# A change to a kernel

A Trainium2 kernel in raw Bass. Each change is traced through the code before it is run; then its result is given, and at the end why.

## The inputs

From the reference program:

~~~python
D_MODEL = 1024
BATCH = 1
SEQ = 512
DEPTH = 1
DEC_BATCH = 8
DEC_SEQ = 4
PAST_LEN = 4096
PAGE_SIZE = 128
D_MIX = D_MODEL
D_POOL = D_MIX // 2
D_CONV = D_MIX - D_POOL
POOL_WINDOWS = (2, 4, 8, 16)
N_POOL_GROUPS = len(POOL_WINDOWS)
POOL_GROUP = D_POOL // N_POOL_GROUPS
POOL_STATE = max(POOL_WINDOWS) - 1
N_CONV_HEADS = 8
CONV_W = 3
CONV_STATE = CONV_W - 1
D_IN = D_POOL + 3 * D_CONV
N_EXPERTS = 32
TOP_K = 4
D_FF = D_MODEL
SWIGLU_LIMIT = 7.0
SWIGLU_ALPHA = 1.702
MOE_BLOCK = 128
EPS = 1e-5
kernel_name = "hybrid_pool_shortconv_moe_adaln_step"
_drawn_inputs = setup_inputs
def setup_inputs(seed: int = 0) -> dict:
    key = jax.random.key(seed)
    ks = jax.random.split(key, 26)
    f32 = jnp.float32
    nrm = lambda k, shape, s: (jax.random.normal(k, shape, f32) * s)
    L = DEPTH
    return {
        "x_prompt": nrm(ks[0], (BATCH, SEQ, D_MODEL), 1.0),
        "x_sample": nrm(ks[1], (DEC_BATCH, DEC_SEQ, D_MODEL), 1.0),
        "state_pool": nrm(ks[2], (L, DEC_BATCH, POOL_STATE, D_POOL), 1.0),
        "state_conv": nrm(ks[3], (L, DEC_BATCH, CONV_STATE, D_CONV), 1.0),
        "c_prompt": nrm(ks[4], (BATCH, D_MODEL), 1.0),
        "c_sample": nrm(ks[5], (DEC_BATCH, D_MODEL), 1.0),
        "norm1": 1.0 + nrm(ks[6], (L, D_MODEL), 0.02),
        "norm2": 1.0 + nrm(ks[7], (L, D_MODEL), 0.02),
        "w_ada": nrm(ks[8], (L, D_MODEL, 6 * D_MODEL), 0.5 * D_MODEL ** -0.5),
        "b_ada": nrm(ks[9], (L, 6 * D_MODEL), 0.02),
        "w_in": nrm(ks[10], (L, D_MODEL, D_IN), D_MODEL ** -0.5),
        "w_pool": nrm(ks[11], (L, N_POOL_GROUPS, POOL_GROUP, POOL_GROUP), POOL_GROUP ** -0.5),
        "pool_scale": 1.0 + nrm(ks[12], (L, D_POOL), 0.1),
        "w_conv": nrm(ks[13], (L, CONV_W, D_CONV), CONV_W ** -0.5),
        "w_out": nrm(ks[14], (L, D_MIX, D_MODEL), D_MIX ** -0.5),
        "w_router": nrm(ks[15], (L, D_MODEL, N_EXPERTS), D_MODEL ** -0.5),
        "b_router": nrm(ks[16], (L, N_EXPERTS), 0.01),
        "w_gate": nrm(ks[17], (L, N_EXPERTS, D_MODEL, D_FF), D_MODEL ** -0.5),
        "b_gate": nrm(ks[18], (L, N_EXPERTS, D_FF), 0.02),
        "w_up": nrm(ks[19], (L, N_EXPERTS, D_MODEL, D_FF), D_MODEL ** -0.5),
        "b_up": nrm(ks[20], (L, N_EXPERTS, D_FF), 0.02),
        "w_down": nrm(ks[21], (L, N_EXPERTS, D_FF, D_MODEL), D_FF ** -0.5),
        "b_down": nrm(ks[22], (L, N_EXPERTS, D_MODEL), 0.02),
        "final_norm": 1.0 + nrm(ks[23], (D_MODEL,), 0.02),
    }
def setup_inputs(seed=0):
    import zlib
    import numpy as np
    out = dict(_drawn_inputs(seed))
    spreads = {}
    factors = {'norm2': 3.49,
     'b_router': 5.018,
     'b_gate': 8.0,
     'b_up': 8.0,
     'b_down': 28.159,
     'final_norm': 8.446}
    for name, (base, spread) in spreads.items():
        noise = np.random.default_rng([zlib.crc32(name.encode()), seed]).standard_normal(out[name].shape)
        drawn = base * np.exp(spread * noise) if base else spread * noise
        out[name] = __import__('jax').numpy.asarray(drawn.astype(out[name].dtype))
    for name, factor in factors.items():
        out[name] = (out[name] * factor).astype(out[name].dtype)
    return out
~~~

## The kernel

This version passes the check below. Parts that the changes do not touch are left out, as marked.

~~~python
import math
from contextlib import ExitStack
import concourse.bass as bass
from concourse import mybir
ALU = mybir.AluOpType
ACT = mybir.ActivationFunctionType
AX = mybir.AxisListType
F32 = mybir.dt.float32
F32R = mybir.dt.float32r
BF16 = mybir.dt.bfloat16
I32 = mybir.dt.int32
U32 = mybir.dt.uint32
P = 128
D = 1024
KT = D // P
SEQ = 512
DEC_B, DEC_T = 8, 4
NS = DEC_B * DEC_T
PT = SEQ // P
TT = PT + 1
NTOK = SEQ + NS
NC = 1 + DEC_B
# ... lines 23 to 27 left out
E = 32
TOPK = 4
# ... lines 30 to 43 left out
TB = 32
SB = 3
CAP = SB * TB
MAX_OV = TOPK * NTOK // (CAP + 1)
Q = 4
QW = D // Q
PARTS = 6
SH1, SC1, G1, SH2, SC2, G2 = range(PARTS)
CPAD = P // Q
# ... lines 53 to 55 left out
LATE = 2
VALS = 6
def hybrid_step(nc, x_prompt, x_sample, state_pool, state_conv, c_prompt, c_sample, norm1, norm2,
# ... lines 59 to 62 left out
    y_dram = nc.dram_tensor("expert_rows", (ROWS, D), F32).ap()
    mod_dram = nc.dram_tensor("mod_rows", (3, NS + 1, D), F32).ap()
    top = ExitStack()
    with top:
        def sem(name):
            return top.enter_context(nc.semaphore(name))
        def keep(name, shape, dt=F32):
            return top.enter_context(nc.sbuf_tensor(name, shape, dt))
        psum = top.enter_context(nc.psum_tensor("acc", [P, 8, HALF], F32))
# ... lines 72 to 79 left out
        x_sb = keep("x_sb", [P, TT, D])
# ... lines 81 to 106 left out
        sel_4 = keep("sel_4", [P, TB])
# ... lines 108 to 177 left out
        lg = [acc_y[0:NS if t == PT else P, t % 2, t // 2 * E:(t // 2 + 1) * E] for t in range(TT)]
        rank_ps = acc_y[:, 0, PT * E:(PT + TT) * E].rearrange("p (t e) -> p t e", e=E)
        cnt_ps = acc_y[:, 0, (PT + TT) * E:(PT + TT + 1) * E]
# ... lines 181 to 188 left out
        pool_step = sem("pool_step")
# ... lines 190 to 274 left out
        POOL_STEPS = 28 + SB + 2 * Q
        CONSTS = 21
        def norm_rows(t):
            return P if t < PT else NS
        block = top.enter_context(nc.Block())
        @block.sync
        def _(sp):
            sp.dma_start(c_rows[0:1, :], c_prompt).then_inc(c_loaded, 16)
            sp.dma_start(c_rows[1:NC, :], c_sample).then_inc(c_loaded, 16)
            sp.dma_start(x_sb[:, 0:PT, :], x_prompt[0].rearrange("(t p) d -> p t d", p=P)).then_inc(x_loaded, 16)
            sp.dma_start(x_sb[0:NS, PT, :], x_sample.rearrange("b t d -> (b t) d")).then_inc(x_loaded, 16)
# ... lines 286 to 306 left out
            sp.wait_ge(x1_ready, PT)
# ... lines 308 to 311 left out
        def _(pool):
            def step(ins):
                step.n += 1
                ins.then_inc(pool_step, 1)
                pool.wait_ge(pool_step, step.n)
# ... lines 317 to 333 left out
            step(pool.affine_select(out=sel_4[:, :], in_=sel_4[:, :], compare_op=ALU.is_ge, fill=0.0, base=0,
                                    pattern=[[-TOPK, TB]], channel_multiplier=1))
            step(pool.affine_select(out=sel_4[:, :], in_=sel_4[:, :], compare_op=ALU.is_ge, fill=0.0, base=TOPK - 1,
                                    pattern=[[TOPK, TB]], channel_multiplier=-1))
# ... lines 338 to 363 left out
            for b in range(SB):
                v = sel_r[:, b, :].rearrange("r (q s) -> r q s", q=Q)
                step(pool.affine_select(out=v, in_=v, compare_op=ALU.is_equal, fill=0.0, base=-TB * b,
                                        pattern=[[0, Q], [-1, TB]], channel_multiplier=1))
            for q in range(Q):
                lo_, hi_ = q * TB, (q + 1) * TB
                step(pool.memset(q_col[lo_:hi_, :], float(q)))
                step(pool.iota(slot_no[lo_:hi_, :], pattern=[[TB, SB]], base=0, channel_multiplier=1,
# ... lines 372 to 375 left out
            assert step.n == POOL_STEPS, step.n
# ... lines 377 to 379 left out
            for i, (p, dst, dst_s) in enumerate(((G1, g1_bc[:, :], g1_bc_s[:, :]),
# ... lines 381 to 385 left out
                for q in range(Q):
                    lo_, cols_ = q * CPAD, slice(p * QW, (p + 1) * QW)
                    pool.dma_start(mod_dram[i, NS:NS + 1, q * QW:(q + 1) * QW], mod[lo_:lo_ + 1, cols_])                        .then_inc(mod_out, 16)
                    pool.dma_start(mod_dram[i, 0:NS, q * QW:(q + 1) * QW].rearrange("(s t) n -> s t n", t=DEC_T),
                                   mod[lo_ + 1:lo_ + NC, cols_].unsqueeze(1).to_broadcast([DEC_B, DEC_T, QW]))                        .then_inc(mod_out, 16)
# ... lines 391 to 401 left out
        def _(act):
# ... lines 403 to 408 left out
            def norm_row(rows_, nrm, loaded):
                for q in range(Q):
                    lo_, hi_ = q * CPAD, q * CPAD + NC
                    act.dma_start(rows_[lo_:hi_, :], nrm[0, q * QW:(q + 1) * QW].partition_broadcast(NC)).then_inc(loaded, 16)
            act.wait_ge(rows_cleared, 4)
            for q in range(Q):
                lo_, hi_ = q * CPAD, q * CPAD + NC
                act.dma_start(mod[lo_:hi_, :].rearrange("p (a n) -> p a n", n=QW),
# ... lines 417 to 425 left out
            def square(t, done):
# ... lines 427 to 429 left out
                act.activation(junk[0:r, :], x_sb[0:r, t, :], ACT.Square,
# ... lines 431 to 481 left out
            act.wait_ge(pool_step, POOL_STEPS)
            for dram in (y_dram,):
                rows_ = dram.rearrange("(p r) n -> p r n", p=P)
                act.dma_start(rows_, zeros[:, :].unsqueeze(1).to_broadcast([P, rows_.shape[1], D]))\
# ... lines 486 to 512 left out
            for t in range(TT):
# ... lines 514 to 526 left out
                if t == PT:
# ... lines 528 to 532 left out
                if t == PT:
# ... lines 534 to 539 left out
        def _(dve):
# ... lines 541 to 557 left out
            def normalise(t, scale_, shift_):
# ... lines 559 to 563 left out
                step(dve.scalar_tensor_tensor(out=h, in0=x_sb[0:r, t, :], scalar=rstd[0:r, t:t + 1],
# ... lines 565 to 569 left out
            def unit_rows(t):
# ... lines 571 to 573 left out
                dve.tensor_scalar(h_row[t % 2][0:r, :], x_sb[0:r, t, :], rstd[0:r, t:t + 1], None, ALU.mult)\
# ... lines 575 to 676 left out
            for t in range(TT):
                r = norm_rows(t)
                if t == 2:
                    dve.wait_ge(pool_step, POOL_STEPS)
                    dve.wait_ge(pm_ready, 2 * GR)
                    step(dve.memset(onehot[:, PT, :, :], 0.0))
                    step(dve.memset(mask_bf[:, PT, :], 0.0))
                if 2 <= t < PT:
                    best(t - 2)
                dve.wait_ge(mix_done, t + 1)
                g1 = (g1_bc if t < PT else g1_bc_s)[0:r, :]
# ... lines 688 to 692 left out
                if t < PT:
# ... lines 694 to 701 left out
                dve.tensor_tensor(x_sb[0:r, t, :], x_sb[0:r, t, :], h, ALU.add).then_inc(x1_ready, 1)
                if t == PT:
                    best(PT - 2)
# ... lines 705 to 709 left out
                sc = a2_bc if t < PT else a2_bc_s
                normalise(t, sc[0:r, 0, :], sc[0:r, 1, :])
            best(PT - 1)
            best(PT)
            dve.sem_inc(mask_ready, 1)
        @block.tensor
        def _(pe):
# ... lines 717 to 745 left out
            pe.wait_ge(pool_step, 2)
# ... lines 747 to 784 left out
            def project(k):
                w = chunk("in", k)
                for f in (2 * k, 2 * k + 1):
# ... lines 788 to 790 left out
                    elif f >= 3 * GR + 2:
                        pe.wait_ge(conv_ready, f - 3 * GR - 1)
                        pe.wait_ge(conv_s_ready, f - 3 * GR - 1)
                    elif f >= 2:
                        pe.wait_ge(z_evac, 2 * (f - 1))
                    for b, (lo_, hi_) in enumerate(((0, PH), (PH, NTOK))):
                        for j in range(KT):
# ... lines 798 to 801 left out
                            mm = pe.matmul(zt[f % 2][:, b, 0:hi_ - lo_], w[:, j, (f % 2) * P:(f % 2 + 1) * P],
                                           h_t[:, j, lo_:hi_], start=(j == 0), stop=(j == KT - 1))
# ... lines 804 to 822 left out
            def mix(t):
# ... lines 824 to 828 left out
                for j in list(range(GR, 2 * GR)) + list(range(GR)):
# ... lines 830 to 834 left out
                    if t == PT:
# ... lines 836 to 884 left out
            pe.wait_ge(x1_ready, PT)
# ... lines 886 to 916 left out
        with ExitStack() as experts:
# ... lines 918 to 921 left out
            ht = sb("ht", [P, SB, KT, TB])
            at_ = sb("at", [P, SB, KT, TB])
# ... lines 924 to 928 left out
            spread_gu = sb("spread_gu", [P, 2, KT, TB])
            bias_gu = sb("bias_gu", [P, 2, CW])
            spread_d = sb("spread_d", [P, KT, TB])
# ... lines 932 to 943 left out
            ov_incl = sb("ov_incl", [P, E])
            g2_q = sb("g2_q", [P, CW])
            weight = sb("weight", [P, SB, CW])
            g2_bc_s = sb("g2_bc_s", [NS, D])
            fn_bc = sb("fn_bc", [P, D])
            picked.insert(0, sb("picked0", [P, TOPK, D]))
            made = picked[0][:, :, :].rearrange("p k d -> p (k d)")
            pick = made[:, 0:TT * TOPK * E].rearrange("p (t k e) -> p t k e", k=TOPK, e=E)
            ov_cmp = made[:, 0:MAX_OV * E].rearrange("p (j e) -> p j e", e=E)
            made_at = MAX_OV * E
            PAIRS = TT * TOPK
            pair_slot = made[:, made_at:made_at + PAIRS * CAP // 2].bitcast(BF16).rearrange("p (n r) -> p n r", r=CAP)
            made_at += PAIRS * CAP // 2
            pair_val = made[:, made_at:made_at + PAIRS * VALS * E // 2].bitcast(BF16)\
                .rearrange("p (n c e) -> p n c e", c=VALS, e=E)
            made_at += PAIRS * VALS * E // 2
            def small(n_, rows_=P):
                return made[0:rows_, made_at:made_at + n_ * E].rearrange("p (n e) -> p n e", e=E)
            rank_vals = small(VALS, CAP)
            made_at += VALS * E
            rank_rows = small(3, CAP)
            made_at += 3 * E
            past = small(SB)
            made_at += SB * E
            slot_gate = small(SB)
            assert made_at + SB * E <= TOPK * D
            fin_ss = sb("fin_ss", [P, TT])
            fin_rstd = sb("fin_rstd", [P, TT])
            warm = sb("warm", [P, 1])
            mm_done = sem("mm_done")
            route_step = sem("route_step")
            shifted = sem("shifted")
            exp_done = sem("exp_done")
            member_ready = sem("member_ready")
            id_done = sem("id_done")
            id_ready = sem("id_ready")
            pairs_ready = sem("pairs_ready")
            table_mm = sem("table_mm")
            table_copied = sem("table_copied")
            rows_by_rank = sem("rows_by_rank")
            table_spread = sem("table_spread")
            table_ready = sem("table_ready")
            row_gathered = sem("row_gathered")
            g2_spread = sem("g2_spread")
            g2_copied = sem("g2_copied")
            ov_listed = sem("ov_listed")
            fn_loaded = sem("fn_loaded")
# ... lines 991 to 996 stand in the diff
            rows_summed = sem("rows_summed")
            tile_done = sem("tile_done")
            s_weighted = sem("s_weighted")
            apart = sem("apart")
            x2_ready = sem("x2_ready")
            fin_set = sem("fin_set")
            fin_sq = sem("fin_sq")
            fin_sqrt = sem("fin_sqrt")
            out_ready = sem("out_ready")
            out_stored = sem("out_stored")
            warmed = sem("warmed")
            ht_ready = sem("ht_ready")
            bias_gu_ready = sem("bias_gu_ready")
            bias_d_ready = sem("bias_d_ready")
            g_read = sem("g_read")
            g_clipped = sem("g_clipped")
            sig_done = sem("sig_done")
            glu_done = sem("glu_done")
            u_read = sem("u_read")
            act_ready = sem("act_ready")
            at_ready = sem("at_ready")
            y_added = sem("y_added")
            y_scaled = sem("y_scaled")
            y_idx_ready = sem("y_idx_ready")
            rows_filled = sem("rows_filled")
            y_stored = sem("y_stored")
            def flat(t):
                return t.rearrange("p b n -> p (b n)")
            gu_ps = [psum[:, b, :] for b in range(SB)]
            g_ps = psum[:, 0:SB, 0:CW]
            y_ps, y_ps_last = psum[:, SB:2 * SB, 0:CW], g_ps
            def gu_of(e):
                return [psum[:, SB + b, :] for b in range(SB)] if isinstance(e, int) and e == 0 else gu_ps
            def gate_of(e, m):
                lo_ = SB if isinstance(e, int) and e == 0 else 0
                return psum[:, lo_:lo_ + SB, m * CW:(m + 1) * CW]
            g2_s_ps = tp[:, 1, 0:QW]
            rank_vals_ps = tp[0:CAP, 1, QW:QW + VALS * E].rearrange("r (c e) -> r c e", e=E)
            slot_vals_ps = tp[:, 0, 0:SB * 3 * E].rearrange("p (b c e) -> p b c e", c=3, e=E)
            id_ps = psum[:, 0, 0:2 * SB].rearrange("p (b i) -> p b i", i=2)
            h2_quarter = h2_dram.rearrange("r (q n) -> (r q) n", n=CW)
            y_quarter = y_dram.rearrange("r (q n) -> (r q) n", n=CW)
            def turned(t):
                return t[:, :, :].rearrange("p b (i k) -> p b k i", k=KT)
            ht_second = y_sb[:, :, :].rearrange("p b (k s) -> p b k s", s=TB)
            def ht_of(e):
                return ht_second if isinstance(e, int) and e == 1 else ht
# ... lines 1044 to 1052 left out
            ov_row_id = sb("ov_row_id", [P, 1], U32)
            ov_tok = sb("ov_tok", [P, 1])
            four = sb("ov_four", [P, 1])
            ov_gate = sb("ov_gate", [P, 1])
            rel = sb("ov_rel", [P, TT, 1])
            row_rank = sb("ov_row_rank", [P, 1])
            past_end = sb("ov_past_end", [P, 1])
            ov_chain = sem("ov_chain")
            ov_cleared = sem("ov_cleared")
            ov_member_ready = sem("ov_member_ready")
            ov_id_mm = sem("ov_id_mm")
            ov_id = sem("ov_id")
            ov_gathered = sem("ov_gathered")
            ov_oh = sem("ov_oh")
            ov_g2_mm = sem("ov_g2_mm")
            ov_g2 = sem("ov_g2")
            ov_tile = sem("ov_tile")
            ov_row_tp = sem("ov_row_tp")
            ov_ht_ready = sem("ov_ht_ready")
            ov_mm = sem("ov_mm")
            ov_bias_in = sem("ov_bias_in")
            ov_g_clipped = sem("ov_g_clipped")
            ov_sig = sem("ov_sig")
            ov_act_ready = sem("ov_act_ready")
            ov_act_tp = sem("ov_act_tp")
            ov_at_ready = sem("ov_at_ready")
            ov_added = sem("ov_added")
            ov_weighted = sem("ov_weighted")
            ov_scaled = sem("ov_scaled")
            ov_x = sem("ov_x")
            ov_done = sem("ov_done")
            tp_flat, ov_g_ps, ov_u_ps, ov_y_ps = [flat(t[:, :, :]) for t in (tp, acc_g, acc_u, acc_y)]
            def blocks(eng, body, again):
                eng.wait_ge(ov_listed, 1)
                n = eng.value_load(n_ov_i[0:1, 0:1], min_val=0, max_val=MAX_OV)
                with eng.If(n > 0):
                    eng.wait_ge(out_stored, 16 * TT)
                    with eng.Fori(0, MAX_OV) as j:
                        with eng.If(j < n):
                            body(j)
                            eng.wait_ge(ov_done, j + 1)
                            eng.nop(nofuse=True)
                    again()
            picked_at = [picked[0], picked[1]] + [slots(n, 2).rearrange("p (k d) -> p k d", k=TOPK) for n in (0, 4, 6)]
            beside = slots(2, 2)
            tokno = beside[:, 0:NTOK]
            oh = beside[:, NTOK:NTOK + LATE * SB * NTOK].rearrange("p (e b n) -> p e b n", e=LATE, b=SB)
            y_at = [y_sb, u_sb]
# ... lines 1101 to 1107 stand in the diff
            @block.sync
            def _(sp):
                sp.wait_ge(rank_done, 1)
                sp.wait_ge(h2_stored[0], 16 * ((TT + 1) // 2))
                sp.wait_ge(h2_stored[1], 16 * (TT // 2))
                sp.wait_ge(row_gathered, 16 * SB)
                for n in range(XSLOTS - OUT_CH, XSLOTS, 2):
                    sp.wait_ge(*used(DENSE_CH - XSLOTS + n))
                    sp.wait_ge(*used(DENSE_CH - XSLOTS + n + 1))
                    kind, j = PAIR_ORDER[(n - 2 * MCH) // 2]
                    sp.dma_start(as_rows(slots(n, 2)), expert_pair(kind, 1, j)).then_inc(slot_loaded[n], 16)
                sp.dma_start(fn_bc[:, :], final_norm.partition_broadcast(P)).then_inc(fn_loaded, 16)
                def load(i, c):
                    n, s = pos(i, c), slot_at(i, c)
                    kind, j = PAIR_ORDER[c // 2]
                    sp.wait_ge(mm_done, n + 1 - (XSLOTS - 1))
                    sp.dma_start(as_rows(slots(s, 2)), expert_pair(kind, i - (kind == "d"), j))\
                        .then_inc(slot_loaded[s], 16)
                for c in range(XSLOTS - 2 * MCH, NCH, 2):
                    load(1, c)
                with sp.Fori(2, E) as i:
                    for c in range(0, NCH, 2):
                        load(i, c)
                for c in range(2 * MCH, NCH, 2):
                    load(E, c)
                sp.wait_ge(y_stored, 16 * SB * (E - LATE))
                for t in (0, 1, 2, PT, 3):
                    r = norm_rows(t)
                    if t == 1:
                        sp.wait_ge(state_stored, 16 * (2 + DEC_B))
                        sp.wait_ge(state_sent, 16 * (1 + DEC_T))
                    if t == 2:
                        sp.wait_ge(mm_done, pos(E - 1, 2 * MCH - 1) + 1)
                    if t == PT:
                        sp.wait_ge(mm_done, NCH * E - MCH)
                    rows_ = y_dram[TOPK * P * t:TOPK * (P * t + r), :]
                    if t < AHEAD:
                        sp.dma_start(picked_at[t][:, :, :].rearrange("p k d -> p (k d)"),
                                     rows_.rearrange("(p k) d -> p (k d)", k=TOPK)).then_inc(picked_in[t], 16)
                    else:
                        sp.dma_start(picked_at[t][:, 0:r // TB, :], rows_.rearrange("(m p) d -> p m d", p=P))\
                            .then_inc(picked_in[t], 16)
                def results(n):
                    for i, t in enumerate(SEQUENCE):
                        sp.wait_ge(out_ready, n * TT + i + 1)
                        dst = y_prompt[0, t * P:(t + 1) * P, :] if t < PT else y_sample.rearrange("b t d -> (b t) d")
                        sp.dma_start(dst, out_at[t][0:norm_rows(t), :]).then_inc(out_stored, 16)
                def body(j):
# ... lines 1156 to 1170 left out
            def _(pool):
# ... lines 1172 to 1179 left out
                        pool.wait_ge(ht_ready, e)
                    if not isinstance(e, int):
                        pool.nop(nofuse=True)
                def gather_block(e, b):
                    idx = row_first[e] if isinstance(e, int) and e < 2 else row_next
                    pool.indirect_dma_start(rows[:, b, :], None, h2_quarter,
                                            bass.IndirectOffsetOnAxis(ap=idx[:, b:b + 1], axis=0),
                                            bounds_check=Q * NTOK - 1, oob_is_err=False).then_inc(row_gathered, 16)
                def scatter_waits(e):
                    pool.wait_ge(y_scaled, e + 1)
                    pool.wait_ge(y_idx_ready, e + 1)
                    if not isinstance(e, int):
                        pool.nop(nofuse=True)
                def scatter_block(b):
                    pool.indirect_dma_start(y_quarter, bass.IndirectOffsetOnAxis(ap=y_idx[:, b:b + 1], axis=0),
                                            y_sb[:, b, :], None, bounds_check=Q * ROWS - 1, oob_is_err=False)\
                        .then_inc(y_stored, 16)
                def gather(e):
                    gather_waits(e)
                    for b in range(SB):
                        gather_block(e, b)
                def scatter(e):
                    scatter_waits(e)
                    for b in range(SB):
                        scatter_block(b)
                def step(i):
                    early = isinstance(i, int) and i < 2
                    last = isinstance(i, int) and i == E - 1
                    if early:
                        gather(i + 1)
                    elif last:
                        scatter(i - 2)
                    else:
                        gather_waits(i + 1)
                        for b in range(SB):
                            gather_block(i + 1, b)
                            if b == 0:
                                scatter_waits(i - 2)
                            scatter_block(b)
                gather(0)
                step(0)
                step(1)
                pool.wait_ge(rows_zeroed, 16)
                step(2)
                with pool.Fori(3, E - 1) as i:
                    step(i)
                step(E - 1)
# ... lines 1227 to 1232 stand in the diff
                    pool.wait_ge(ov_id, j + 1)
                    pool.nop(nofuse=True)
                    pool.indirect_dma_start(ov_rows, None, h2_dram,
                                            bass.IndirectOffsetOnAxis(ap=ov_row_id[:, 0:1], axis=0),
                                            bounds_check=NTOK - 1, oob_is_err=False).then_inc(ov_gathered, 16)
                blocks(pool, body, lambda: None)
            @block.scalar
            def _(act):
                def y_out(e):
                    act.wait_ge(y_added, e + 1)
                    if not (isinstance(e, int) and e == 0):
                        act.wait_ge(y_stored, 16 * SB * e)
                    act.activation(y_idx[:, :].unsqueeze(2), at_e(table[:, :, :, 1], e), ACT.Identity,
                                   bias=q_col[:, 0:1]).then_inc(y_idx_ready, 1)
                def sigmoid(e):
                    act.wait_ge(g_clipped, e + 1)
                    if not (isinstance(e, int) and e == 0):
                        act.wait_ge(at_ready, e)
                    act.activation(s_sb[:, :, :], g_sb[:, :, :], ACT.Sigmoid, scale=ALPHA).then_inc(sig_done, 1)
                def step(i):
                    if not (isinstance(i, int) and i < 2):
                        y_out(i - 2)
                    sigmoid(i)
                act.wait_ge(shifted, 1)
                act.activation(gates[:, :, :], gates[:, :, :], ACT.Exp).then_inc(exp_done, 1)
                act.wait_ge(g2_spread, 2)
                act.activation(g2_q[:, :], tp[:, 0, 0:CW], ACT.Copy).then_inc(g2_copied, 1)
                for q in range(Q):
                    act.activation(g2_bc_s[:, q * QW:(q + 1) * QW], g2_s_ps[q * NS:(q + 1) * NS, :], ACT.Copy)\
                        .then_inc(g2_copied, 1)
                act.wait_ge(table_mm, 1)
                act.activation(rank_vals[:, :, :], rank_vals_ps, ACT.Copy).then_inc(table_copied, 1)
                step(0)
                step(1)
                act.wait_ge(table_ready, 1)
                step(2)
                with act.Fori(3, E - 1) as i:
                    step(i)
                y_out(E - 3)
                sigmoid(E - 1)
                act.wait_ge(fin_set, 2)
                act.wait_ge(act_ready, E)
                act.activation(warm[:, :], warm[:, :], ACT.Sqrt).then_inc(warmed, 1)
                def squares(n):
                    for i, t in enumerate(SEQUENCE):
                        r, k = norm_rows(t), n * TT + i
                        act.wait_ge(x2_ready, i + 1)
                        if k:
                            act.wait_ge(fin_sq, k)
                        act.activation(square_out[0:r, :], x_sb[0:r, t, :], ACT.Square,
# ... lines 1283 to 1300 left out
            def _(dve):
# ... lines 1302 to 1324 left out
                                      ALU.add).then_inc(id_ready, 1)
                def turn_rows(e):
                    dve.wait_ge(row_gathered, 16 * SB * (e + 1))
                    dve.transpose(ht_of(e)[:, :, :, :], turned(rows)).then_inc(ht_ready, 1)
                def turn_act(e):
                    dve.wait_ge(act_ready, e + 1)
                    if isinstance(e, int) and e == E - 1:
                        dve.transpose(ht[:, :, :, :], turned(a_sb)).then_inc(at_ready, 1)
                        return
                    if not (isinstance(e, int) and e == 0):
                        dve.wait_ge(mm_done, pos(e, NCH - 1) + 1)
                    dve.transpose(at_[:, :, :, :], turned(a_sb)).then_inc(at_ready, 1)
                def weigh(e):
                    if isinstance(e, int) and e == 0:
                        dve.wait_ge(g2_copied, 1)
                    else:
                        dve.wait_ge(y_scaled, e)
                    for b in range(SB):
                        in_prompt, in_sample = [table[:, b, e:e + 1, f] if isinstance(e, int) else
                                                table[:, b, bass.ds(e, 1), f] for f in (3, 2)]
                        dve.tensor_scalar(weight[:, b, :], g2_q[:, :], in_prompt, in_sample, ALU.mult, ALU.add)\
                            .then_inc(weight_ready, 1)
                def y_add(e, done):
                    last = isinstance(e, int) and e == E - 1
                    dve.wait_ge(mm_done, done)
                    dve.wait_ge(bias_d_ready, 2 * (e + 1))
                    if not (isinstance(e, int) and e == 0) and not last:
                        dve.wait_ge(y_stored, 16 * SB * e)
                    y, out_ = (y_ps_last, y_at[1]) if last else (y_ps, y_sb)
                    dve.tensor_tensor(out_[:, :, :], y, bias_d[:, :].unsqueeze(1).to_broadcast([P, SB, CW]), ALU.add)\
                        .then_inc(y_added, 1)
                    dve.wait_ge(y_added, e + 1)
                    dve.wait_ge(weight_ready, SB * (e + 1))
                    dve.tensor_tensor(out_[:, :, :], out_[:, :, :], weight[:, :, :], ALU.mult).then_inc(y_scaled, 1)
                def which_token(n):
                    for b in range(SB):
                        dve.tensor_scalar(oh[:, n, b, :], tokno, table[:, b, E - LATE + n, 0:1], None, ALU.is_equal)\
                            .then_inc(oh_ready, 1)
                def add_pairs(t):
                    rows_ = picked_at[t][:, :, :]
                    dve.wait_ge(picked_in[t], 16)
                    dve.tensor_tensor(rows_[:, 0:2, :], rows_[:, 0:2, :], rows_[:, 2:4, :], ALU.add).then_inc(sum_step, 1)
                def add_rows(t):
                    rows_ = picked_at[t][:, :, :]
                    dve.wait_ge(sum_step, t + 1)
                    dve.tensor_tensor(rows_[:, 0, :], rows_[:, 0, :], rows_[:, 1, :], ALU.add).then_inc(rows_summed, 1)
                    dve.wait_ge(rows_summed, t + 1)
                    dve.tensor_tensor(x_sb[:, t, :], x_sb[:, t, :], rows_[:, 0, :], ALU.add).then_inc(x_added, 1)
# ... lines 1373 to 1380 stand in the diff
                        dve.tensor_tensor(v, add, by_quarter(g2_bc_s[:, :]), ALU.mult).then_inc(s_weighted, 1)
                        dve.wait_ge(s_weighted, 1)
                        add = v
                    dve.tensor_tensor(x, x, add, ALU.add).then_inc(x2_ready, 1)
                def gate_up_bias(e):
                    col = bcol[:, 0:2, :, e:e + 1] if isinstance(e, int) else bcol[:, 0:2, :, bass.ds(e, 1)]
                    dve.tensor_copy(spread_gu[:, :, :, :], col.to_broadcast([P, 2, KT, TB])).then_inc(bias_gu_ready, 1)
                    dve.wait_ge(bias_gu_ready, 2 * e + 1)
                    if not (isinstance(e, int) and e == 0):
                        dve.wait_ge(u_read, e)
                    dve.transpose(bias_gu[:, :, :].rearrange("p m n -> p (m n)"),
                                  spread_gu[:, :, :, :].rearrange("p m j s -> p (m j s)")).then_inc(bias_gu_ready, 1)
                def down_bias(e):
                    dve.tensor_copy(spread_d[:, :, :], at_e(bcol[:, 2, :, :], e).to_broadcast([P, KT, TB]))\
                        .then_inc(bias_d_ready, 1)
                    dve.wait_ge(bias_d_ready, 2 * e + 1)
                    if not (isinstance(e, int) and e == 0):
                        dve.wait_ge(y_added, e)
                    dve.transpose(bias_d[:, :], spread_d[:, :, :].rearrange("p j s -> p (j s)")).then_inc(bias_d_ready, 1)
                def plus(m):
                    return bias_gu[:, m:m + 1, :].to_broadcast([P, SB, CW])
                def step(i):
                    first = isinstance(i, int) and i == 0
                    last = isinstance(i, int) and i == E - 1
                    if not (isinstance(i, int) and i < 2):
                        weigh(i - 2)
                    if not first:
                        turn_act(i - 1)
                    if not first and not last:
                        ids_next(i + 1)
                    if not (isinstance(i, int) and i < 2):
                        y_add(i - 2, pos(i, 0))
                    dve.wait_ge(mm_done, pos(i, 2 * MCH - 1) + 1)
                    dve.wait_ge(bias_gu_ready, 2 * i + 2)
                    dve.tensor_tensor(g_sb[:, :, :], gate_of(i, 0), plus(0), ALU.add).then_inc(g_read, 1)
                    dve.wait_ge(g_read, i + 1)
                    dve.tensor_scalar(g_sb[:, :, :], g_sb[:, :, :], LIMIT, None, ALU.min).then_inc(g_clipped, 1)
                    dve.tensor_tensor(u_sb[:, :, :], gate_of(i, 1), plus(1), ALU.add).then_inc(u_read, 1)
                    dve.wait_ge(u_read, i + 1)
                    dve.tensor_scalar(u_sb[:, :, :], u_sb[:, :, :], LIMIT, -LIMIT, ALU.min, ALU.max)\
                        .then_inc(glu_done, 1)
                    dve.wait_ge(sig_done, i + 1)
                    dve.tensor_tensor(g_sb[:, :, :], g_sb[:, :, :], s_sb[:, :, :], ALU.mult).then_inc(glu_done, 1)
                    dve.wait_ge(glu_done, 2 * i + 2)
                    if not first:
                        dve.wait_ge(at_ready, i)
                    dve.scalar_tensor_tensor(out=a_sb[:, :, :], in0=u_sb[:, :, :], scalar=1.0, in1=g_sb[:, :, :],
                                             op0=ALU.add, op1=ALU.mult).then_inc(act_ready, 1)
# ... lines 1429 to 1530 left out
                def finish(n, t):
                    r, k = norm_rows(t), n * TT + SEQUENCE.index(t)
# ... lines 1533 to 1537 left out
                    dve.scalar_tensor_tensor(out=out_at[t][0:r, :], in0=x_sb[0:r, t, :], scalar=fin_rstd[0:r, t:t + 1],
# ... lines 1539 to 1542 left out
                add_tile(PT)
                finish(0, 1)
                add_tile(2)
                finish(0, PT)
# ... lines 1547 to 1550 left out
                def body(j):
# ... lines 1552 to 1578 left out
                    dve.tensor_scalar(oh[:, 0, 0, :], tokno, ov_tok[:, 0:1], None, ALU.is_equal).then_inc(ov_oh, 1)
# ... lines 1580 to 1594 left out
                    for t in range(TT):
                        r = norm_rows(t)
                        g2 = (ov_g if t < PT else g2_bc_s)[0:r, :]
# ... lines 1598 to 1602 left out
                        dve.tensor_tensor(x_sb[0:r, t, :], x_sb[0:r, t, :], ov_add[0:r, :], ALU.add).then_inc(ov_x, 1)
# ... lines 1604 to 1606 left out
                def again():
                    for t in SEQUENCE:
# ... lines 1609 to 1611 left out
            def _(pe):
                def row_ids(e):
# ... lines 1614 to 1616 left out
                    for b in range(SB):
                        for t in range(TT):
                            for q in range(Q):
                                mm = pe.matmul(id_ps[q * TB:(q + 1) * TB, b, :], member[:, t, b * TB:(b + 1) * TB],
# ... lines 1621 to 1635 left out
                def gate_up(i):
# ... lines 1637 to 1641 left out
                    for j in range(0, MCH, step_):
# ... lines 1643 to 1646 left out
                        for kk in range(KC * step_):
                            k = j * KC + kk
                            for b in range(SB):
                                for q in range(Q):
                                    mm = pe.matmul(gu_of(i)[b][q * TB:(q + 1) * TB, :].rearrange("p (m n) -> p m n", m=2),
# ... lines 1652 to 1656 left out
                def down(i):
# ... lines 1658 to 1662 left out
                    elif not (isinstance(i, int) and i == 1):
                        pe.wait_ge(y_added, i - 1)
                    out_, x = (y_ps_last, ht) if last else (y_ps, at_)
                    for c in range(2 * MCH, NCH, 2):
# ... lines 1667 to 1669 left out
                        for kk in range(2 * KC):
                            k = (c - 2 * MCH) * KC + kk
                            for b in range(SB):
                                for q in range(Q):
                                    mm = pe.matmul(out_[q * TB:(q + 1) * TB, b, :], x[:, b, k, :],
# ... lines 1675 to 1678 left out
                for q in range(Q):
                    mm = pe.matmul(tp[q * TB:(q + 1) * TB, 0, 0:CW], sel_p[:, q, 0:TB], mod_g2[:, :], start=True, stop=True)
# ... lines 1681 to 1688 left out
                pe.wait_ge(u_read, 1)
                down(1)
                with pe.Fori(2, E) as i:
                    gate_up(i)
                    down(i)
                down(E)
                def body(j):
                    pe.wait_ge(ov_member_ready, j + 1)
                    for t in range(TT):
                        mm = pe.matmul(ov_y_ps[:, 0:5], ov_member[:, t, :], held[:, t, :], start=(t == 0),
                                       stop=(t == TT - 1))
                    mm.then_inc(ov_id_mm, 1)
                    pe.wait_ge(ov_gathered, 16 * j + 16)
                    for k in range(KT):
                        mm = pe.transpose(tp_flat[:, k * P:(k + 1) * P], ov_rows[:, k * P:(k + 1) * P], ident[:, :])
                    mm.then_inc(ov_row_tp, 1)
                    pe.wait_ge(ov_ht_ready, j + 1)
                    for c in range(NCH):
                        m = c // MCH
                        out_, x = (ov_g_ps, ov_u_ps, ov_y_ps)[m], (ov_ht, ov_ht, ov_at)[m]
                        if c == 2 * MCH:
                            pe.wait_ge(ov_act_ready, 2 * j + 2)
                            for k in range(KT):
                                mm = pe.transpose(tp_flat[:, k * P:(k + 1) * P], ov_u[:, k * P:(k + 1) * P],
                                                  ident[:, :])
                            mm.then_inc(ov_act_tp, 1)
                            pe.wait_ge(ov_at_ready, j + 1)
                        pe.wait_ge(raw_loaded[c % SLOTS],
                                   j * (16 * NCH // SLOTS) + 16 * (LOADS + c // SLOTS + 1))
                        w = raw[c % SLOTS][:, :].rearrange("p (k h n) -> p k h n", k=KC, h=2)
                        for kk in range(KC):
                            k = (c % MCH) * KC + kk
                            for h in range(2):
                                mm = pe.matmul(out_[:, h * HALF:(h + 1) * HALF], x[:, k * P:(k + 1) * P],
                                               w[:, kk, h, :], start=(k == 0), stop=(k == KT - 1))
                        mm.then_inc(ov_mm, 1)
                    for q in range(Q):
                        mm = pe.matmul(tp[:, q // 2, (q % 2) * QW:(q % 2 + 1) * QW], sel_p[:, q, :], mod_g2[:, :],
                                       start=True, stop=True)
                    mm.then_inc(ov_g2_mm, 1)
                    pe.wait_ge(ov_weighted, j + 1)
                    pe.wait_ge(ov_oh, j + 1)
                    for t in range(TT):
                        r = norm_rows(t)
                        if t >= 2:
                            pe.wait_ge(ov_scaled, TT * j + t - 1)
                        for h in range(2):
# ... lines 1736 to 1772 stand in the diff
        "w_ada", "b_ada", "w_in", "w_pool", "pool_scale", "w_conv", "w_out", "w_router", "b_router",
        "w_gate", "b_gate", "w_up", "b_up", "w_down", "b_down", "final_norm"]
_OUTS = [(1, SEQ, D), (DEC_B, DEC_T, D), (1, 1, PAST, DP), (1, 1, CPAST, DP),
         (1, DEC_B, PAST, DP), (1, DEC_B, CPAST, DP)]
def kernel(**inputs):
    import numpy as _np
    import concourse.bacc as _bacc
    from concourse import mybir as _mybir
    from concourse.bass_utils import run_bass_kernel_spmd as _run
    nc = _bacc.Bacc("TRN2", target_bir_lowering=False, num_devices=1)
    arrays, args = {}, []
    for name in _INS:
        a = _np.ascontiguousarray(inputs[name])
        arrays[f"in_{name}"] = a
        args.append(nc.dram_tensor(f"in_{name}", a.shape, _mybir.dt.from_np(a.dtype), kind="ExternalInput").ap())
    for i, shape in enumerate(_OUTS):
        args.append(nc.dram_tensor(f"out_{i}", shape, F32, kind="ExternalOutput").ap())
    hybrid_step(nc, *args)
    r = _run(nc, [arrays], core_ids=[0])
    return tuple(r.results[0][f"out_{i}"] for i in range(len(_OUTS)))
~~~

## The check

Each version is built for the chip and then run in the instruction-level simulator with its race detector on. The run must end, and the outputs must be finite and agree with the reference within bounds. A version can fail by a data race, a semaphore race, a deadlock, NaN or inf, wrong values, a read of memory that it has not written, or a refusal by the build. The simulator fills memory that was never written with NaN and refuses most reads of bytes that still belong to an earlier tile.

## Change 1, to the kernel above

~~~diff
--- before.py
+++ after.py
@@ -991,6 +991,7 @@
             picked_in = [sem(f"picked_in{t}") for t in range(TT)]
             sum_step = sem("sum_step")
             x_added = sem("x_added")
+            x_added_p = sem("x_added_p")
             weight_ready = sem("weight_ready")
             numbered = sem("numbered")
             oh_ready = sem("oh_ready")
@@ -1101,7 +1102,8 @@
             tile_ps = [psum[:, 4 * i:4 * i + 4, 0:CW] for i in (1, 0)]
             out_at = [ring_a[:, 2 * SLOT_F + t * D:2 * SLOT_F + (t + 1) * D] for t in range(TT)]
             SEQUENCE = [0, 1, PT, 2, 3]
-            AHEAD = 2
+            AHEAD = 4
+            BY_DVE = 2
             square_out = ring_a[:, 2 * SLOT_F + TT * D:2 * SLOT_F + (TT + 1) * D]
             def by_quarter(v):
                 return v.rearrange("p (q n) -> p q n", q=Q)
@@ -1227,6 +1229,16 @@
                 pool.wait_ge(mm_done, pos(E - 1, 2 * MCH - 1) + 1)
                 pool.iota(tokno, pattern=[[Q, NTOK]], base=0, channel_multiplier=0,
                           allow_small_or_imprecise_dtypes=True).then_inc(numbered, 1)
+                for t in range(BY_DVE, PT):
+                    rows_ = picked_at[t][:, :, :]
+                    n = POOL_STEPS + 2 * (t - BY_DVE)
+                    pool.wait_ge(picked_in[t], 16)
+                    pool.tensor_tensor(rows_[:, 0:2, :], rows_[:, 0:2, :], rows_[:, 2:4, :], ALU.add)\
+                        .then_inc(pool_step, 1)
+                    pool.wait_ge(pool_step, n + 1)
+                    pool.tensor_tensor(rows_[:, 0, :], rows_[:, 0, :], rows_[:, 1, :], ALU.add).then_inc(pool_step, 1)
+                    pool.wait_ge(pool_step, n + 2)
+                    pool.tensor_tensor(x_sb[:, t, :], x_sb[:, t, :], rows_[:, 0, :], ALU.add).then_inc(x_added_p, 1)
                 def body(j):
                     pool.memset(ov_rows, 0.0).then_inc(ov_cleared, 1)
                     pool.wait_ge(ov_cleared, j + 1)
@@ -1373,8 +1385,10 @@
                 def add_tile(t):
                     r, i = norm_rows(t), SEQUENCE.index(t)
                     dve.wait_ge(tile_done, i + 1)
-                    if t < AHEAD:
+                    if t < BY_DVE:
                         dve.wait_ge(x_added, t + 1)
+                    elif t < PT:
+                        dve.wait_ge(x_added_p, t - BY_DVE + 1)
                     x, add = by_quarter(x_sb[0:r, t, :]), tile_ps[i % 2][0:r, :, :]
                     if t == PT:
                         v = by_quarter(picked_at[t][0:r, 1, :])
@@ -1736,37 +1750,38 @@
                             mm = pe.matmul((ov_g_ps, ov_u_ps)[t % 2][0:r, h * HALF:(h + 1) * HALF], oh[:, 0, 0, t * P:t * P + r],
                                            ov_y[:, h * HALF:(h + 1) * HALF], start=True, stop=True)
                         mm.then_inc(ov_tile, 1)
-                def last_experts(t):
+                def last_expert(t, n):
                     r, i = norm_rows(t), SEQUENCE.index(t)
-                    if i >= 2:
+                    if i >= 2 and n == 0:
                         pe.wait_ge(x2_ready, i - 1)
-                    for n in range(LATE):
-                        if t == 0:
-                            pe.wait_ge(y_scaled, E - LATE + n + 1)
-                        for b in range(SB):
-                            for q in range(Q):
-                                lo_, hi_ = q * TB, (q + 1) * TB
-                                mm = pe.matmul(tile_ps[i % 2][0:r, q, :], oh[lo_:hi_, n, b, t * P:t * P + r],
-                                               y_at[n][lo_:hi_, b, :], start=(n == 0 and b == 0),
-                                               stop=(t < AHEAD and n == LATE - 1 and b == SB - 1))
-                    if t < AHEAD:
-                        mm.then_inc(tile_done, 1)
-                    if t == PT:
-                        mm.then_inc(apart, 1)
+                    if i == 0:
+                        pe.wait_ge(y_scaled, E - LATE + n + 1)
+                    for b in range(SB):
+                        for q in range(Q):
+                            lo_, hi_ = q * TB, (q + 1) * TB
+                            mm = pe.matmul(tile_ps[i % 2][0:r, q, :], oh[lo_:hi_, n, b, t * P:t * P + r],
+                                           y_at[n][lo_:hi_, b, :], start=(n == 0 and b == 0),
+                                           stop=(t < PT and n == LATE - 1 and b == SB - 1))
+                    if n == LATE - 1:
+                        mm.then_inc(tile_done if t < PT else apart, 1)
                 def other_experts(t):
                     r, i = norm_rows(t), SEQUENCE.index(t)
                     pe.wait_ge(picked_in[t], 16)
-                    if t == PT:
-                        pe.wait_ge(apart, 1)
+                    pe.wait_ge(apart, 1)
                     for q in range(Q):
                         for m in range(r // TB):
                             mm = pe.matmul(tile_ps[i % 2][m * TB:(m + 1) * TB, q, :], sel_4[:, :],
                                            picked_at[t][:, m, q * CW:(q + 1) * CW], start=False, stop=True)
                     mm.then_inc(tile_done, 1)
                 pe.wait_ge(oh_ready, LATE * SB)
-                for t in SEQUENCE:
-                    last_experts(t)
-                    if t >= AHEAD:
+                for t in SEQUENCE[0:2]:
+                    last_expert(t, 0)
+                for t in SEQUENCE[0:2]:
+                    last_expert(t, 1)
+                for t in SEQUENCE[2:]:
+                    last_expert(t, 0)
+                    last_expert(t, 1)
+                    if t == PT:
                         other_experts(t)
                 blocks(pe, body, lambda: None)
 _INS = ["x_prompt", "x_sample", "state_pool", "state_conv", "c_prompt", "c_sample", "norm1", "norm2",
~~~

### Trace

1. The diff, hunk by hunk.
 - New semaphore `x_added_p`.
 - `AHEAD` goes from 2 to 4; `BY_DVE = 2` is new.
 - Pool, after the `tokno` iota: a loop for t = 2, 3 adds `picked_at[t]` rows in three instructions, using `pool_step`, `picked_in[t]`, `x_added_p`, and writes `x_sb[:, t, :]`.
 - DVE `add_tile`: waits `x_added` for t < 2, `x_added_p` for t = 2, 3, none of these for t = 4.
 - PE: `last_experts` becomes `last_expert(t, n)`; tiles 0 and 1 are interleaved over n; `other_experts` runs only for t = PT = 4.
 - Unchanged but reading `AHEAD`: the sync loop `for t in (0, 1, 2, PT, 3)`, which chooses the layout of the load.

2. Load layout. With AHEAD = 4, t = 2 and 3 take `picked_at[t][:, :, :]...` from `rows_.rearrange("(p k) d -> p (k d)", k=TOPK)`. Row TOPK*(P*t+p)+k lands at partition p, slot k, which is what a sum over k needs. For t = 4 the branch stays `(m p) d -> p m d` with r = 32, r//TB = 1. Thus `other_experts(4)` has one m and uses `sel_4`, as before. The shape of `picked_at[2]` is `slots(0, 2)` seen as k = 4, d = 1024, so [P, 4, 1024], and the full write matches.

3. Are the slots free when loaded? `picked_at` is [picked0, picked1, slots(0,2), slots(4,2), slots(6,2)]. t = 2 uses slots 0-1, t = 3 slots 4-5, t = 4 slots 6-7. The sync waits are `mm_done` at pos(E-1, 2*MCH-1)+1 before t = 2 and NCH*E-MCH before t = 4, and t = 3 follows on the same queue. The old load wrote all four m slots of t = 2 and 3 too (r//TB = 4), so the bytes and the waits are the same. `beside = slots(2,2)` is untouched.

4. Is the Pool add legal? Operands `rows_` and `x_sb` are SBUF fp32, no PSUM. The Trainium skill, on the GPSIMD engine, lists elementwise `tensor_tensor` as slower but available there. In-place output over in0 is exact (same access pattern). All three operands of each instruction have 128 partitions.

5. Pool counts. `n = POOL_STEPS + 2*(t-2)`. `pool_step` ends the first block at POOL_STEPS, asserted by `assert step.n == POOL_STEPS, step.n`. The first add makes POOL_STEPS+1, waited as n+1; the second makes POOL_STEPS+2, waited; for t = 3, +3 and +4. Each wait is satisfiable only by the preceding increment, and Pool waits after each, so no two are in flight. Other waiters use `pool_step >= POOL_STEPS` or smaller: in ACT (`act.wait_ge(pool_step, POOL_STEPS)`), DVE at t == 2 and PE (`pe.wait_ge(pool_step, 2)`); all are met long before. Does a left-out Pool line also increment it after the assertion? The assertion counts only `step`; the printed later Pool instructions use `mod_out`, `row_gathered`, `y_stored`, `numbered`, `ov_cleared`, `ov_gathered`. The local `step(i)` in the second block is another function and touches no `pool_step`. Closed as far as the printed lines show.

6. Cross-core reads on Pool: the skill warns that consecutive Pool instructions are not a barrier between cores. Each partition here is read and written by its own core, and waits separate the adds anyway. The third instruction reads row 0 and in t = 3 the first instruction touches other slots, so no wait is needed between them.

7. `x_sb[:, t, :]` for t = 2, 3. Who else touches it? Writers: the sync load with `x_loaded` and the phase-one `dve.tensor_tensor(x_sb[0:r, t, :]...).then_inc(x1_ready, 1)`; readers `normalise` and its neighbours on DVE and ACT `square`. Pool's add follows `picked_in[t]`, set by the sync DMA after `y_stored` 16*SB*(E-LATE) and `mm_done` near the end. `mm_done` of expert 31 follows gathers of `h2_dram`, which were stored from `normalise` output. So the phase-one reads and writes of `x_sb` precede. Does the detector see that through semaphores? Sync itself waits `h2_stored` in full, whose DMAs depend on DVE's rows for all t, and Pool takes that order through `picked_in[t]`. ACT's squares feed rstd, which feeds DVE. The chain is complete.

8. Later access: DVE `add_tile(t)` does `dve.tensor_tensor(x, x, add, ALU.add)` after `x_added_p` >= 1 for t = 2 and >= 2 for t = 3. Pool order gives t = 2 first, then t = 3. May two unordered increments of `x_added_p` meet a wait? Between them Pool waits for `picked_in[3]` and for two `pool_step` values; engine queues for GpSimd are strict FIFO, though the skill says the cores of consecutive instructions are not mutually barred. Is x_added_p = 1 reachable by the t = 3 increment? The t = 3 add sits after the waits on `pool_step`, which are attached to Pool instructions issued after the t = 2 final add. An instruction is complete when all eight cores are done, and each core serves in order, so the later completion implies the earlier. Closed.

9. Tail collision: Pool then runs `blocks(pool, body, ...)`, which waits `ov_listed` and, if n > 0, `out_stored` 16*TT. `ov_rows` memset follows that, ordered. `tokno` overlap: `slots(2,2)` is disjoint from 0-1, 4-5.

10. Does Pool's loop stall anything? Before it, iota sets `numbered`, so `which_token` on DVE proceeds. Pool waits `picked_in[2]` and `picked_in[3]`, both sync DMAs. Sync needs `y_stored` 16*SB*30; Pool's last scatter is `step(E - 1)` scattering expert 29: 30 experts, all issued before the iota. No cycle.

11. PE order. SEQUENCE = [0, 1, 4, 2, 3]. First pass: last_expert(0,0) waits `y_scaled` 31; (1,0); then (0,1) waits 32; (1,1). `tile_ps[0]` is banks 4-7, `tile_ps[1]` banks 0-3. Tile 0 writes banks 4-7, tile 1 banks 0-3.

12. Early start hazard: previously tile 1 began only after both `y_scaled` 32. Now (1,0) writes banks 0-3 when only `y_scaled` 31 is met. Who uses banks 0-3 then? `y_ps_last = g_ps = psum[:, 0:SB, 0:CW]` is banks 0-2: `down(E)` writes the last expert's result there, and DVE `y_add(E-1)` reads it: `dve.tensor_tensor(out_, y, bias_d...).then_inc(y_added, 1)` from `y_ps_last`, then multiplies to `y_scaled` 32. Matmul (1,0) with `start=(n == 0 and b == 0)` overwrites banks 0, 1, 2. The `y_scaled` >= 31 wait covers only expert 30, whose source was `y_ps` in banks 3-5.

13. Is there another wait covering it? `pe.wait_ge(oh_ready, LATE * SB)` is 6, counting `which_token(n)` for n = 0, 1. Where DVE calls them relative to `y_add(E-1)` is in left-out lines 1429 to 1530. In `last_expert(1, 0)`, i = 1, so neither `x2_ready` nor `y_scaled` is waited. `oh_ready` protects only if some `which_token` is issued after `y_add(E-1)`, which cannot be read here. A natural place is before it, while PE runs `down(E)`: `tokno` needs only `numbered`, after mm_done pos(E-1, 2*MCH-1)+1. `y_add(E-1)` must wait for all of `down(E)`.

14. Follow the likely order: PE ends `down(E)`, meets `oh_ready` and `y_scaled` 31 already, and runs (0,0) on banks 4-7: 12 matmuls. Then (1,0) writes bank 0 while DVE reads banks 0-2 in `y_add(E-1)`. The DVE read starts from `mm_done` and covers 3*CW elements from PSUM at about one per cycle. Nothing printed orders the two. Also (0,0) writes banks 4-5, `y_ps` of expert 30; `y_scaled` 31 orders that read. So the fault is particular to tile 1.

15. Other places. `apart` >= 1 is set by last_expert(4,1); `other_experts(4)` waits. For t = 2, i = 3 waits `x2_ready` 2; t = 3 waits 3; t = 4 waits 1, freeing banks 4-7 from tile 0. `tile_done` increments: tiles 0, 1, 4, 2, 3, in PE order, match `add_tile`'s i+1. `stop` for tiles 2, 3 is at n = 1, b = 2, set; for 4 it comes in `other_experts`. Start flags: tiles 0 and 1 have disjoint banks, so interleaving clears no bits across groups.

16. Finding: the Pool path closes everywhere, by step 5 and step 8. The weak point is `last_expert(1, 0)` overwriting banks 0-2 that `y_add(E-1)` still reads, ordered by no printed wait except possibly the placement of `which_token`. A bank written by TensorE against a VectorE read is expected to be reported as a data race; wrong values would only come after it. The forecast is a data race, tempered by the left-out DVE order.

Verdict before the run: it fails with a data race (chance of passing: 27 in 100).

### Result

The version failed with a data race.

~~~text
PsumBankConflict: PSUM bank conflict (core 0): DVE READ(acc) and the earlier PE WRITE(acc) both use PSUM bank 0, partitions 0-31, and nothing orders them: the earlier instruction is PE instruction #7045 and engine DVE is only synchronized with PE instructions through #7024.
Prior Instruction I-3702 :  PE Matmult out=[dt.float32@acc_set:[[4096, 128], [1, 256]]] in=[dt.float32@y_sb_set+512:[[768, 32], [1, 256]], dt.float32@raw_b_set+5856:[[12288, 32], [1, 128]]] start_tensor_calc=False stop_tensor_calc=False tile_size=(32, 128) tile_position=(0, 0) 
Current Instruction I-2644 : DVE TensorTensor wait:S[bias_d_ready]>=64 out=[dt.float32@u_sb_set:[[768, 128], [1, 768]]] in=[dt.float32@acc_set:[[4096, 128], [512, 3], [1, 256]], dt.float32@bias_d_set:[[256, 128], [0, 3], [1, 256]]] op=AluOpType.add  update:S[y_added]++1
~~~

## Trying a fix

Step 12 found it: `last_expert(1, 0)`, PE #7045, writes bank 0 before the DVE read that increments `y_added`; DVE knows PE only through #7024. PE must wait for `y_added` at `E`, at tile 1's first pass alone, so tile 0 keeps its early start.

~~~diff
--- before.py
+++ after.py
@@ -1757,4 +1757,6 @@
                     if i == 0:
                         pe.wait_ge(y_scaled, E - LATE + n + 1)
+                    if i == 1 and n == 0:
+                        pe.wait_ge(y_added, E)
                     for b in range(SB):
                         for q in range(Q):
~~~

`y_added` reaches 32 when the read of banks 0-2 completes, and bank 3 was released at `y_scaled` 31. The read needs only `down(E)`, already issued by PE, so no cycle arises. The remaining risks are a left-out use of `AHEAD` on DVE that would now cover tiles 2 and 3, and the order of the Pool increments of `x_added_p`. Both seem unlikely, so a pass is expected. Chance of passing: 85 in 100.

The patched version passed the check.

The pass confirms in simulation that the added wait orders the reported pair; the patched version was not run on a chip. It cures the fault and gives up the early start of tile 1's first pass, keeping the interleaving. Against "PE must wait for `y_added` at `E`": `y_scaled` at 32 would also order it, later. Against "The read needs only `down(E)`": it also waits for `bias_d_ready`, which DVE itself increments. The forecast's worry about `AHEAD` rested on left-out lines.

## Why change 1 failed

The deciding rule is in the Trainium skill's PSUM page: a TensorE write and a VectorE read on one bank and quadrant at the same time raise an error, and the read mostly gets wrong data. Before the change, tile 1 came after tile 0's n = 1 wait, `y_scaled` >= 32, which follows the read.

A late read would also find expert 31's sums overwritten. A run on the chip can therefore end in that error or with wrong values (not run).

The trace in hindsight. The trace's forecast was right, and for the right cause. Steps 12 and 14 decided it, and they hold: of `y_scaled`, only 31 is awaited before tile 1's first pass, and the wait on `oh_ready` does not cover the read.

Step 13 rested on left-out lines and guessed that `which_token` stands before `y_add(E-1)`. The message bears the guess out: PE had met `oh_ready` at 6 and written bank 0 with nothing to order the read before it, so all six increments stand before the read in DVE's order. The pass of the patched version supports the Pool closures of steps 5 to 10 in simulation. No second fault showed.

To carry over. When accumulation passes over several PSUM tiles are interleaved, check for each tile's first write which wait now stands before it, and whether the waits in force cover the last access to those banks by another engine, under any name.
